# A change to a kernel

A Trainium2 kernel in Tile. Each change is traced through the code before it is run; then its result is given, and at the end why.

## The inputs

From the reference program:

~~~python
D_MODEL = 1024
BATCH = 1
SEQ = 1024
DEPTH = 1
D_MIX = D_MODEL
EPS = 1e-6
NEG = -1e30
FORCE = 1e6
F_FLOOR = 1e-30
NSA_HEADS = 8
NSA_KV_GROUPS = 2
NSA_HD = 64
CMP_LEN = 32
CMP_STRIDE = 16
CMP_HID = 256
SEL_BLOCK = 64
SEL_TOPK = 16
SEL_QBLOCK = 32
WINDOW = 512
WIN_QBLOCK = 128
HG_HEADS = 4
HG_DK = 128
HG_DV = 128
HG_CHUNK = 64
D_FF = 2752
NSA_WIDTH = NSA_HEADS * NSA_HD
HG_WIDTH = HG_HEADS * HG_DV
KV_W = NSA_KV_GROUPS * NSA_HD
IN_SIZES = (NSA_WIDTH, KV_W, KV_W, KV_W, KV_W, KV_W, KV_W, NSA_HEADS * 3,
            HG_HEADS * HG_DK, HG_HEADS * HG_DK, HG_WIDTH, HG_WIDTH)
IN_COLS = sum(IN_SIZES)
IN_SPLITS = tuple(int(v) for v in np.cumsum(IN_SIZES)[:-1])
kernel_name = "hymba_nsa_hgrn2_macaron_alibi"
_drawn_inputs = setup_inputs
def setup_inputs(seed: int = 0) -> dict:
    key = jax.random.key(seed)
    ks = jax.random.split(key, 20)
    nrm = lambda k, shape, s: jax.random.normal(k, shape, jnp.float32) * s
    gain = lambda k, shape: 1.0 + 0.02 * jax.random.normal(k, shape, jnp.float32)
    L = DEPTH
    return {
        "x": jax.random.normal(ks[0], (BATCH, SEQ, D_MODEL), jnp.float32),
        "ffn1_norm": gain(ks[1], (L, D_MODEL)),
        "ffn1_w_gu": nrm(ks[2], (L, D_MODEL, 2 * D_FF), D_MODEL ** -0.5),
        "ffn1_w_down": nrm(ks[3], (L, D_FF, D_MODEL), D_FF ** -0.5),
        "mix_norm": gain(ks[4], (L, D_MODEL)),
        "w_in": nrm(ks[5], (L, D_MODEL, IN_COLS), D_MODEL ** -0.5),
        "cmp_pos_k": nrm(ks[6], (L, CMP_LEN, NSA_HD), 0.02),
        "cmp_pos_v": nrm(ks[7], (L, CMP_LEN, NSA_HD), 0.02),
        "cmp_k_w1": nrm(ks[8], (L, CMP_LEN * NSA_HD, CMP_HID), (CMP_LEN * NSA_HD) ** -0.5),
        "cmp_k_w2": nrm(ks[9], (L, CMP_HID, NSA_HD), CMP_HID ** -0.5),
        "cmp_v_w1": nrm(ks[10], (L, CMP_LEN * NSA_HD, CMP_HID), (CMP_LEN * NSA_HD) ** -0.5),
        "cmp_v_w2": nrm(ks[11], (L, CMP_HID, NSA_HD), CMP_HID ** -0.5),
        "hgrn_lower_bound": nrm(ks[12], (L, HG_HEADS * HG_DK), 0.1),
        "hgrn_out_norm": gain(ks[13], (L, HG_DV)),
        "w_out": nrm(ks[14], (L, D_MIX, D_MODEL), D_MIX ** -0.5),
        "ffn2_norm": gain(ks[15], (L, D_MODEL)),
        "ffn2_w_gu": nrm(ks[16], (L, D_MODEL, 2 * D_FF), D_MODEL ** -0.5),
        "ffn2_w_down": nrm(ks[17], (L, D_FF, D_MODEL), D_FF ** -0.5),
        "final_norm": gain(ks[18], (D_MODEL,)),
    }
def setup_inputs(seed=0):
    import zlib
    import numpy as np
    out = dict(_drawn_inputs(seed))
    spreads = {}
    factors = {'ffn1_norm': 5.719,
     'mix_norm': 4.62,
     'cmp_pos_k': 200.0,
     'cmp_pos_v': 200.0,
     'hgrn_out_norm': 19.886,
     'ffn2_norm': 21.707,
     'final_norm': 24.589}
    for name, (base, spread) in spreads.items():
        noise = np.random.default_rng([zlib.crc32(name.encode()), seed]).standard_normal(out[name].shape)
        drawn = base * np.exp(spread * noise) if base else spread * noise
        out[name] = __import__('jax').numpy.asarray(drawn.astype(out[name].dtype))
    for name, factor in factors.items():
        out[name] = (out[name] * factor).astype(out[name].dtype)
    return out
~~~

## The kernel

This version passes the check below. Parts that the changes do not touch are left out, as marked.

~~~python
import math
from contextlib import ExitStack
import numpy as np
import concourse.bass as bass
import concourse.tile as tile
from concourse import mybir
F32 = mybir.dt.float32
F32R = mybir.dt.float32r
I32 = mybir.dt.int32
U8 = mybir.dt.uint8
BF = mybir.dt.bfloat16
AF = mybir.ActivationFunctionType
OP = mybir.AluOpType
# ... lines 14 to 19 stand in the diff
MAGIC = float(0x5F3759DF)
def gu_cols(j):
    n = min(128, FF - j * 128)
# ... lines 23 to 29 stand in the diff
TILED = {"ffn1_w_gu": GU, "w_in": WIN, "w_out": WOUT, "ffn2_w_gu": GU}
def offsets(spec):
    at, o = {}, 0
    for k, cols in spec.items():
        n = sum(b - a for a, b in cols)
        at[k] = o, n
        o += n * D
    return at
def tiled(w, spec):
    out = []
    for cols in spec.values():
        t = np.concatenate([w[:, a:b] for a, b in cols], axis=1)
        out.append(t.reshape(KT, 128, -1).transpose(1, 0, 2).reshape(-1))
    return np.concatenate(out)
def layout(inputs):
# ... lines 45 to 48 left out
    a["gt"] = np.concatenate([a[k][0].reshape(KT, 128).T for k in ("ffn1_norm", "mix_norm", "ffn2_norm")], axis=1)
# ... lines 50 to 52 left out
class Net:
# ... lines 54 to 57 left out
    def wsrc(self, name, key):
        o, n = self.off[name][key]
        return self.i[name][o:o + n * D].rearrange("(p k c) -> p k c", p=128, k=KT)
    def nm(self, s):
        self.n += 1
        return f"{s}_{self.n}"
    def consts(self, ctx):
        tc, nc = self.tc, self.nc
        c = self.cp = ctx.enter_context(tc.tile_pool(name="const", bufs=1))
# ... lines 67 to 73 left out
        self.gb = self.cp.tile([128, D], F32, name=self.nm("gb"), tag="gb")
        self.nc.sync.dma_start(out=self.gb[:], in_=ap.to_broadcast([128, D]))
    def load_gains_t(self):
        self.gt = self.cp.tile([128, 3 * KT], F32, name="gt")
        self.nc.scalar.dma_start(out=self.gt[:], in_=self.i["gt"])
    def banks(self, ctx, **tags):
        self.ps = ctx.enter_context(self.tc.tile_pool(name=self.nm("ps"), bufs=1, space=PSUM, reuse_waits="tile"))
        self.tags = tags
    def bank(self, tag="a"):
        return self.ps.tile([128, 512], F32, name=self.nm("b"), tag=tag, bufs=self.tags[tag])
    def split(self, hi, lo, src, hi_eng="pool", lo_eng="dve"):
        nc = self.nc
        if hi_eng == "pool":
            nc.gpsimd.tensor_scalar(out=hi, in0=src, scalar1=1.0, scalar2=1.0, op0=OP.mult, op1=OP.mult)
        else:
            nc.scalar.activation(out=hi, in_=src, func=AF.Copy)
        eng = nc.gpsimd if lo_eng == "pool" else nc.vector
        eng.tensor_tensor(out=lo, in0=src, in1=hi.bitcast(F32), op=OP.subtract)
    def mm3(self, ps, wh, wl, xh, xl, first, last):
        mm = self.nc.tensor.matmul
        mm(ps, wh, xh, start=first, stop=False)
        mm(ps, wh, xl, start=False, stop=False)
        mm(ps, wl, xh, start=False, stop=last)
    def rsqrt(self, pool, ss, n, count, tag, more=None):
# ... lines 98 to 100 left out
        if more is None:
            nc.vector.tensor_scalar(out=v, in0=ss, scalar1=1.0 / count, scalar2=EPS, op0=OP.mult, op1=OP.add)
        else:
            nc.vector.scalar_tensor_tensor(out=v, in0=ss, scalar=EPS, in1=more, op0=OP.add, op1=OP.add)
        nc.vector.tensor_scalar(out=y.bitcast(I32), in0=v.bitcast(I32), scalar1=-0.5, scalar2=MAGIC,
                                op0=OP.mult, op1=OP.add)
        nc.vector.tensor_scalar(out=u, in0=v, scalar1=-0.5, scalar2=None, op0=OP.mult)
        for _ in range(3):
            if n == 1:
                nc.vector.scalar_tensor_tensor(out=a, in0=y, scalar=y, in1=u, op0=OP.mult, op1=OP.mult)
            else:
                nc.vector.tensor_tensor(out=a, in0=y, in1=y, op=OP.mult)
                nc.vector.tensor_tensor(out=a, in0=a, in1=u, op=OP.mult)
            nc.vector.scalar_tensor_tensor(out=y, in0=a, scalar=1.5, in1=y, op0=OP.add, op1=OP.mult)
# ... lines 115 to 117 left out
    def norm_rows(self, pool, h, half):
# ... lines 119 to 126 left out
        for i in range(4):
            xn = pool.tile([128, D], F32, name=self.nm("xn"), tag="xn", bufs=4)
            if i % 2:
                nc.gpsimd.tensor_scalar(out=xn[:], in0=h[half * 4 + i][:], scalar1=r[i], scalar2=1.0, op0=OP.mult, op1=OP.mult)
            else:
                nc.vector.tensor_scalar(xn[:], h[half * 4 + i][:], r[i], None, op0=OP.mult)
            xs.append(xn)
        return xs
    def norm_cols(self, xs, xh, xl, half, tag, gi):
        nc = self.nc
        for kt in range(KT):
            b = self.bank(tag)
            for i in range(4):
                nc.tensor.transpose(b[:, i * 128:(i + 1) * 128], xs[i][:, kt * 128:(kt + 1) * 128], self.ident[:])
            g = self.gt[:, gi * KT + kt:gi * KT + kt + 1]
            hi = xh[kt // 2][half][:, kt % 2, :]
            nc.scalar.activation(out=hi, in_=b[:], func=AF.Copy, scale=g)
            nc.vector.scalar_tensor_tensor(out=xl[kt // 2][half][:, kt % 2, :], in0=b[:], scalar=g,
                                           in1=hi.bitcast(F32), op0=OP.mult, op1=OP.subtract)
    def normR(self, pool, h, half, ones, R, hr):
# ... lines 147 to 152 left out
        b = self.bank("b") if half else self.b0
        dg = pool.tile([128, 4, 128], F32, name=self.nm("dg"), tag="jk", bufs=1)
        nc.vector.tensor_tensor(out=dg[:], in0=self.ident[:, None, :].to_broadcast([128, 4, 128]),
                                in1=y[:, :, None].to_broadcast([128, 4, 128]), op=OP.mult)
# ... lines 157 to 159 left out
    def splitT(self, raw, X, kt, half, gi):
        nc = self.nc
        kp, e = kt // 2, kt % 2
        nc.sync.dma_start(out=raw[:, e, :], in_=self.i["xt"][kt * 128:kt * 128 + 128, half * 512:half * 512 + 512])
        g = self.gt[:, gi * KT + kt:gi * KT + kt + 1]
        hi = X[0][kp][half][:, e, :]
# ... lines 166 to 174 left out
        for _ in range(9):
            nc.tensor.matmul(b[:], z[:, 128:256], z[:, :512], start=True, stop=True)
    def xt_tiles(self, pool, halves=(0, 1), kps=range(4)):
        t = [[[None, None] for _ in range(4)] for _ in range(2)]
        for half in halves:
            for kp in kps:
                for hl in range(2):
                    t[hl][kp][half] = pool.tile([128, 2, 512], F32R, name=self.nm("xT"), tag="xT", bufs=16)
        return t
    def wtile(self, pool, name, key, todo=None):
        nc, W = self.nc, self.WW
        src = self.wsrc(name, key)
        n = src.shape[2]
        h = pool.tile([128, KT, W], F32R, name=self.nm("wh"), tag="wh", bufs=2)
        l = pool.tile([128, KT, W], F32R, name=self.nm("wl"), tag="wl", bufs=2)
        raw = [pool.tile([128, 4, W], F32, name=self.nm("wr"), tag="wr", bufs=2) for _ in range(2)]
        def part(k0, m, *how):
            k = slice(k0, k0 + m)
            r = raw[k0 // 4][:, k0 % 4:k0 % 4 + m, :n]
            nc.sync.dma_start(out=r, in_=src[:, k])
            self.split(h[:, k, :n], l[:, k, :n], r, *how)
        if todo is None:
            for kh in range(2):
                part(kh * 4, 4)
        else:
            todo += [part]
        return [[t[:, kt, :n] for kt in range(KT)] for t in (h, l)]
    def wpages(self, name, key):
        src = self.wsrc(name, key)
        h, l = [], []
        for kp in range(4):
            raw = self.ap.tile([128, 2, 256], F32, name=self.nm("wr"), tag="kr", bufs=4)
            self.nc.sync.dma_start(out=raw[:], in_=src[:, 2 * kp:2 * kp + 2])
            th, tl = (self.qp.tile([128, 2, 256], F32R, name=self.nm("wq"), tag="qa", bufs=16) for _ in range(2))
            self.split(th[:], tl[:], raw[:])
            h += [th[:, 0, :], th[:, 1, :]]
            l += [tl[:, 0, :], tl[:, 1, :]]
        return h, l
    def gemm_fm(self, ps, w, c0, n, x, half):
        for _ in self.gemm_fm_steps(ps, w, c0, n, x, half):
            pass
    def gemm_fm_steps(self, ps, w, c0, n, x, half):
        for kt in range(KT):
# ... lines 218 to 223 left out
        for kt in range(KT):
# ... lines 225 to 229 left out
    def ffn(self, pool, wp, h, x, name, first, norm=None, early=None, mid=None, njt=22, chunk=2):
        nc = self.nc
        w_down = self.i[name + "_w_down"][0]
        for j0 in range(0, njt, chunk):
            js = list(range(j0, min(j0 + chunk, njt)))
            HT = {}
            DW = {}
            w = dict(first) if j0 == 0 else {}
            def evac(j, half, g, u):
# ... lines 239 to 245 left out
                hh = pool.tile([128, 512], F32R, name=self.nm("hh"), tag="ht", bufs=8)
                hl = n == 128 and pool.tile([128, 512], F32R, name=self.nm("hl"), tag="ht", bufs=8)
# ... lines 248 to 280 left out
            for ch in range(2):
                for j in js:
                    n = min(128, FF - j * 128)
                    raw = pool.tile([128, 512], F32, name=self.nm("dr"), tag="dr", bufs=3)
# ... lines 285 to 292 left out
            for tt in range(NT):
                if mid and tt == 4 and j0 + chunk >= njt:
                    mid()
                for ch in range(2):
                    b = self.bank("b")
                    c0 = (tt % 4) * 128
                    for j in js:
                        n = min(128, FF - j * 128)
                        hh, hl = HT[j, tt // 4]
# ... lines 302 to 310 left out
        for _ in self.gemm_tm_steps(ps, w, n, x, tt):
            pass
    def gemm_tm_steps(self, ps, w, n, x, tt):
        half, c0 = tt // 4, (tt % 4) * 128
        for kt in range(KT):
# ... lines 316 to 324 left out
    def mixer_consts(self, tp):
        nc, c = self.nc, self.cp
        tmp = tp.tile([128, 4, 128], F32, name="ctmp", tag="sg", bufs=2)
# ... lines 328 to 347 left out
        nc.vector.tensor_tensor(out=e[:], in0=lb[:], in1=lb[:], op=OP.subtract)
        nc.scalar.activation(out=e[:], in_=e[:], func=AF.Exp)
        nc.vector.reciprocal(out=r[:], in_=e[:])
        nc.vector.tensor_tensor(out=e[:], in0=e[:], in1=r[:], op=OP.mult)
        self.lb = c.tile([128, 4], F32, name="lbv")
        self.lb1 = c.tile([128, 4], F32, name="lb1")
        nc.vector.tensor_tensor(out=self.lb[:], in0=e[:], in1=e[:], op=OP.subtract)
        nc.vector.tensor_scalar(self.lb1[:], self.lb[:], -1.0, 1.0, op0=OP.mult, op1=OP.add)
        self.onorm = c.tile([128, 1], F32, name="onorm")
        nc.sync.dma_start(out=self.onorm[:], in_=self.i["hgrn_out_norm"].rearrange("o d -> d o"))
    def hgrn_proj(self, p, wp, x, hh, u):
        nc = self.nc
        w = self.wtile(wp, "w_in", ("qf", hh))
        for half in range(2):
            t = u[half]
            b = self.bank()
            yield from self.gemm_fm_steps(b[:], w, 0, 128, x, half)
            q = t["q"] = p.tile([128, 512], F32, name=self.nm("q"), tag="qfk", bufs=12)
            nc.scalar.activation(out=q[:], in_=b[:], func=AF.Sigmoid)
            nc.vector.tensor_tensor(out=q[:], in0=b[:], in1=q[:], op=OP.mult)
            b = self.bank()
            yield from self.gemm_fm_steps(b[:], w, 128, 128, x, half)
# ... lines 370 to 372 left out
            nc.scalar.activation(out=k[:], in_=b[:], func=AF.Sigmoid, scale=-1.0)
            nc.vector.tensor_scalar(f[:], f[:], self.lb1[:, hh:hh + 1], self.lb[:, hh:hh + 1], op0=OP.mult, op1=OP.add)
            nc.vector.tensor_scalar(f[:], f[:], 1e-30, None, op0=OP.max)
            nc.vector.tensor_scalar(k[:], k[:], self.lb1[:, hh:hh + 1], None, op0=OP.mult)
        w = self.wtile(wp, "w_in", ("vg", hh))
        for half in range(2):
# ... lines 379 to 381 left out
            for c in range(4):
                b = self.bank()
                self.gemm_tm(b[:, :256], w, 256, x, half * 4 + c)
                nc.scalar.activation(out=g[:, c, :], in_=b[:, 128:256], func=AF.Sigmoid)
                nc.vector.tensor_tensor(out=g[:, c, :], in0=b[:, 128:256], in1=g[:, c, :], op=OP.mult)
                nc.scalar.activation(out=v[:, c, :], in_=b[:, 0:128], func=AF.Copy)
                yield
    def hgrn_unit(self, p, t, half, states, mo):
# ... lines 390 to 392 left out
        A = p.tile([128, 4, 128], F32, name=self.nm("A"), tag="A", bufs=2)
        ft = p.tile([128, 512], F32, name=self.nm("ft"), tag="ft", bufs=2)
        def score(m=128):
            b = self.bank("b")
# ... lines 397 to 408 left out
        nc.vector.tensor_tensor(out=q[:], in0=q[:], in1=f[:], op=OP.mult)
        nc.vector.tensor_tensor(out=A[:], in0=b, in1=bc(self.ident), op=OP.mult)
        F, o = f[:], 0
        for l in range(7):
# ... lines 413 to 418 left out
            nc.vector.tensor_tensor(out=qv, in0=qv, in1=F2[:, :, 0:1].to_broadcast([128, n, m]), op=OP.mult)
            nc.vector.tensor_tensor(out=kv, in0=kv, in1=F2[:, :, 1:2].to_broadcast([128, n, m]), op=OP.mult)
            nc.vector.tensor_tensor(out=ft[:, o:o + n], in0=F2[:, :, 0], in1=F2[:, :, 1], op=OP.mult)
            if m < 32:
                nc.vector.copy_predicated(out=A[:], mask=bc(self.lev[l]), data=b)
            else:
                for i in range(0, 128, 2 * m):
                    sl = slice(i, i + m), slice(None), slice(i + m, i + 2 * m)
                    nc.scalar.activation(out=A[sl], in_=b[sl], func=AF.Copy)
            F = ft[:, o:o + n]
            o += n
            yield
        b = self.bank("b")
# ... lines 432 to 434 left out
        KTt = p.tile([128, 4, 128], F32, name=self.nm("KT"), tag="KT", bufs=2)
        nc.scalar.activation(out=KTt[:], in_=b[:].rearrange("p (c t) -> p c t", c=4), func=AF.Copy)
        yield
        nst = 4 if half == 0 else 3
        ub = self.bank("b")
        for c in range(nst):
            mm(ub[:, c * 128:c * 128 + 128], KTt[:, c, :], v[:, c, :], start=True, stop=True)
        for c in range(nst):
            ns = p.tile([128, 128], F32, name=self.nm("st"), tag="st", bufs=8)
# ... lines 444 to 446 left out
            else:
                nc.vector.scalar_tensor_tensor(out=ns[:], in0=states[-1][:], scalar=F[:, c:c + 1], in1=us,
                                               op0=OP.mult, op1=OP.add)
            states.append(ns)
        sts = states[half * 4:half * 4 + 4]
        yield
        ob = self.bank("b")
        for c in range(4):
            s = slice(c * 128, c * 128 + 128)
            mm(ob[:, s], A[:, c, :], v[:, c, :], start=True, stop=sts[c] is None)
            if sts[c] is not None:
                mm(ob[:, s], q[:, s], sts[c][:], start=False, stop=True)
        yield
# ... lines 460 to 463 left out
                                 accum_out=ss[:, c:c + 1])
        r = self.rsqrt(p, ss[:], 4, 128, "hr")
        for c in range(4):
            nc.vector.scalar_tensor_tensor(out=o4[:, c, :], in0=ob[:, c * 128:c * 128 + 128], scalar=r[:, c:c + 1],
                                           in1=g[:, c, :], op0=OP.mult, op1=OP.mult)
        yield
        b = self.bank("b")
        for c in range(4):
# ... lines 472 to 493 stand in the diff
        self.vcm = sp.tile([64, 2, 64], F32, name="vcm")
        nc.vector.tensor_scalar(self.kch[:, :, 63], self.ident[:, 0:2], 0.0, None, op0=OP.mult)
        nc.vector.tensor_scalar(self.kcl[:, 63:64], self.ident[:, 0:1], 0.0, None, op0=OP.mult)
# ... lines 497 to 503 stand in the diff
            for par in range(2):
                for ih in range(2):
                    for g in range(2):
                        pb = slice(par * 64, par * 64 + 64)
                        src = v[g * 64:g * 64 + 64, par::2, ih:ih + 63]
                        pc = posT[pb, s * 16 + ih * 8:s * 16 + ih * 8 + 8]
                        nc.vector.tensor_tensor(out=fl[pb, ih * 8:ih * 8 + 8, g, :], in0=src,
                                                in1=pc[:, :, None].to_broadcast([64, 8, 63]), op=OP.add)
                yield
            hb = [self.bank("b") for _ in range(2)]
            for i in range(0, 16, 2):
                w1t = p.tile([128, 2, 256], F32, name=self.nm("w1"), tag="kr", bufs=4)
                nc.sync.dma_start(out=w1t[:], in_=w1[:, i:i + 2, :])
                for ii in range(2):
                    for m in range(2):
# ... lines 519 to 525 stand in the diff
            if s == 0:
                b = self.bank("b")
                for m in range(2):
                    mm(b[:64, :126], w2t[:, m, :], hid[:, m, :], start=m == 0, stop=m == 1)
                for g in range(2):
                    src = b[0:64, g * 63:g * 63 + 63]
                    for r in range(2):
                        nc.vector.tensor_copy(out=self.kch[r * 64:r * 64 + 64, g, :63], in_=src)
                    nc.vector.tensor_tensor(out=self.kcl[g * 64:g * 64 + 64, :63], in0=src,
                                            in1=self.kch[0:64, g, :63].bitcast(F32), op=OP.subtract)
            else:
                b = self.bank("b")
                for g in range(2):
                    for m in range(2):
                        mm(b[:63, g * 64:g * 64 + 64], hid[:, m, g * 63:g * 63 + 63], w2t[:, m, :],
# ... lines 541 to 543 left out
    def att_proj_kv(self, p, wp, x):
        nc = self.nc
        w = self.wtile(wp, "w_in", "v")
        self.vraw = p.tile([128, 8, 256], F32, name="vraw", tag="vraw")
        self.gate = p.tile([128, 8, 24], F32, name="gate")
        for tt in range(8):
            b = self.bank()
            self.gemm_tm(b[:, :280], w, 280, x, tt)
            nc.scalar.activation(out=self.vraw[:, tt, :], in_=b[:, :256], func=AF.Copy)
            nc.scalar.activation(out=self.gate[:, tt, :], in_=b[:, 256:280], func=AF.Sigmoid)
            yield
        w = self.wtile(wp, "w_in", "k")
        self.kraw = [[None, None], [None, None]]
        for s in range(2):
            for half in range(2):
                b = self.bank()
                yield from self.gemm_fm_steps(b[:], w, s * 128, 128, x, half)
# ... lines 561 to 586 stand in the diff
        nc.gpsimd.iota(d[:], pattern=[[1, 1024]], base=-896, channel_multiplier=-1,
                       allow_small_or_imprecise_dtypes=True)
        nc.gpsimd.affine_select(out=d[:], in_=d[:], pattern=[[-1, 1024]], base=896, channel_multiplier=1,
                                compare_op=OP.is_ge, fill=-1e30)
        self.dsel = d
        d = p.tile([128, 640], F32, name="dwin")
        nc.gpsimd.iota(d[:], pattern=[[1, 640]], base=-512, channel_multiplier=-1,
                       allow_small_or_imprecise_dtypes=True)
        nc.gpsimd.affine_select(out=d[:], in_=d[:], pattern=[[-1, 640]], base=512, channel_multiplier=1,
                                compare_op=OP.is_ge, fill=-1e30)
        nc.gpsimd.affine_select(out=d[:], in_=d[:], pattern=[[1, 640]], base=-1, channel_multiplier=-1,
                                compare_op=OP.is_ge, fill=-1e30)
        self.dwin = d
        d = p.tile([128, 120], F32, name="dcmp")
        nc.gpsimd.iota(d[:], pattern=[[16, 120]], base=31 - 16 * 56, channel_multiplier=-1,
                       allow_small_or_imprecise_dtypes=True)
        nc.gpsimd.affine_select(out=d[:], in_=d[:], pattern=[[-16, 120]], base=16 * 56 - 31, channel_multiplier=1,
                                compare_op=OP.is_ge, fill=-1e30)
        self.dcmp = d
# ... lines 606 to 629 stand in the diff
        h = g * 4 + hh
        slope = 2.0 ** -(h + 1)
# ... lines 632 to 638 stand in the diff
        def seg(ka, kl, w, dst, tab, mi):
            b = self.bank()
            mm(b[:, :w], qa[:, qc], ka, start=True, stop=False)
            mm(b[:, :w], qa[rows, qc], kl, start=False, stop=True)
            br, j = mi
            out = st[:, br:br + 1] if j == 0 else st[:, 9 + br:10 + br]
            nc.vector.tensor_tensor_reduce(out=dst, in0=b[:, :w], in1=tab, op0=OP.add, op1=OP.max, scale=slope,
                                           scalar=-3.0e38 if j == 0 else st[:, br:br + 1], accum_out=out)
            return out
        mx = []
        for br, s in ((1, 0), (2, 1)):
            k0 = 0 if s == 0 else lo
            j = 0
            for half in range(2):
                a, e = max(k0, half * 4), min(qb + 1, half * 4 + 4)
# ... lines 654 to 657 left out
                if s == 0:
                    dst, tab = P1[:, a * 128:e * 128], self.dsel[:, 896 + (a - qb) * 128:896 + (e - qb) * 128]
                else:
                    dst = P2[:, (a - lo) * 128:(e - lo) * 128]
                    tab = self.dwin[:, 512 + (a - qb) * 128:512 + (e - qb) * 128]
                m = seg(self.KA[s, g, half][:, kc], self.KL[s, half][rows, kc], w, dst, tab, (br, j))
                j += 1
            mx.append((br, m))
        m = seg(self.kch[:, g, :], self.kcl[rows, :], 64, P2[:, 640:704], self.dcmp[:, 56 - 8 * qb:120 - 8 * qb], (0, 0))
        mx.append((0, m))
        for br, m in mx:
            nc.vector.tensor_scalar(st[:, 3 + br:4 + br], m, -1.0, None, op0=OP.mult)
        rng = {1: P1[:, :(qb + 1) * 128], 2: P2[:, :(qb + 1 - lo) * 128], 0: P2[:, 640:704]}
        for br in (1, 2, 0):
            nc.scalar.activation(out=rng[br], in_=rng[br], func=AF.Exp, bias=st[:, 3 + br:4 + br],
                                 accum_out=st[:, 6 + br:7 + br])
        nc.vector.reciprocal(out=st[:, 6:9], in_=st[:, 6:9])
        for br in (1, 2, 0):
            nc.gpsimd.tensor_scalar(out=rng[br], in0=rng[br], scalar1=st[:, 6 + br:7 + br],
                                    scalar2=self.gate[:, qb, h * 3 + br:h * 3 + br + 1], op0=OP.mult, op1=OP.mult)
        return P1, P2
    def att_pv(self, p, g, qb, Ps, raw, M):
        nc = self.nc
        mm = nc.tensor.matmul
        lo = max(0, qb - 4)
        v = self.vraw
        blocks = [(0, kb * 128, 128, v[:, kb, g * 64:g * 64 + 64]) for kb in range(qb + 1)]
        blocks += [(1, (kb - lo) * 128, 128, v[:, kb, 128 + g * 64:192 + g * 64]) for kb in range(lo, qb + 1)]
        blocks += [(1, 640, 63, self.vcm[:63, g, :])]
        O = self.bank("o")
        ts = []
        def pv(n):
            i, c, w, v = blocks[n]
            pb = slice(n % 2 * 64, n % 2 * 64 + 64)
            mm(O[pb], v, ts[n][:w], start=n < 2, stop=n >= len(blocks) - 2, tile_position=(0, n % 2 * 64))
        parts = 0
        for n, (i, c, w, v) in enumerate(blocks):
            if n * 4 >= parts * len(blocks):
                parts += 1
                yield
            b = self.bank("b")
            for hh in range(4):
                nc.tensor.transpose(b[:w, hh * 128:hh * 128 + 128], Ps[hh][i][:, c:c + w], self.ident[:])
            t = p.tile([128, 512], F32, name=self.nm("pt"), tag="pt", bufs=5)
            self.evac += 1
            if self.evac % 5 < 3:
                nc.scalar.activation(out=t[:w], in_=b[:w], func=AF.Copy)
            else:
                nc.vector.tensor_copy(out=t[:w], in_=b[:w])
            ts.append(t)
            if n % 2 and n > 2:
                pv(n - 3)
                pv(n - 2)
        for n in range(len(blocks) // 2 * 2 - 2, len(blocks)):
            pv(n)
        tmp = p.tile([64, 4, 128], F32, name=self.nm("ot"), tag="ot", bufs=2)
        nc.scalar.activation(out=tmp[:], in_=O[64:128].rearrange("p (h q) -> p h q", h=4), func=AF.Copy)
        qc = slice((qb % 4) * 128, (qb % 4) * 128 + 128)
        for e in range(2):
            t = tmp[:, e::2, :]
            o = raw[e * 64:e * 64 + 64, :, qc]
            nc.vector.tensor_tensor(out=o, in0=O[0:64].rearrange("p (h q) -> p h q", h=4)[:, e::2, :], in1=t, op=OP.add)
        if M:
            self.split(M[0][:, :, qc], M[1][:, :, qc], raw[:, :, qc])
    def wout(self, p, M, half, hspill):
        nc = self.nc
        mm = nc.tensor.matmul
        for cq in range(4):
            c = slice(cq * 256, cq * 256 + 256)
            w = self.wpages("w_out", cq)
            for tt in range(half * 4, half * 4 + 4):
                r = p.tile([128, 256], F32, name=self.nm("res"), tag="res", bufs=4)
                row = hspill[tt * 128:(tt + 1) * 128, c]
                nc.sync.dma_start(out=r[:], in_=row)
                b = self.bank("w")
                for _ in self.gemm_tm_steps(b[:, :256], w, 256, M, tt):
                    yield
                nc.vector.tensor_tensor(out=r[:], in0=b[:, :256], in1=r[:], op=OP.add)
                nc.sync.dma_start(out=row, in_=r[:])
def body(ctx, tc, ins, out):
    nc = tc.nc
    net = Net(tc, ins, out)
    net.consts(ctx)
    net.WW = 280
    x = ins["x"][0]
    hspill = ctx.enter_context(tc.tile_pool(name="spill", bufs=1, space=DRAM)).tile([S, D], F32, name="hspill")
    pool = lambda c, name, side=None: c.enter_context(tc.tile_pool(name=name, bufs=1, side=side, reuse_waits="tile"))
    def banks(c=[None], **tags):
        if c[0] is not None:
            c[0].close()
        c[0] = ExitStack()
# ... lines 749 to 751 left out
    xp = net.xp = pool(ctx, "xp")
    cw = ExitStack()
    wp = pool(cw, "wp1")
    with ExitStack() as cf:
        hp = pool(cf, "h1", "right")
        np_ = pool(cf, "n1", "right")
        pp = pool(cf, "f1", "right")
        h = [hp.tile([128, D], F32, name=f"h{tt}") for tt in range(NT)]
        ld = lambda tt: nc.sync.dma_start(out=h[tt][:], in_=x[tt * 128:(tt + 1) * 128, :])
        X = net.xt_tiles(xp)
# ... lines 762 to 767 left out
        raws = lambda: [np_.tile([128, 2, 512], F32, name=net.nm("xn"), tag="xn", bufs=4) for _ in range(4)]
        raw, todo = raws(), []
        w = {0: net.wtile(wp, "ffn1_w_gu", 0, todo)}
        for kt in range(KT):
            net.splitT(raw[kt // 2], X, kt, 0, 0)
            if kt % 2 == 0:
                todo[0](kt, 2, "act")
        w[1] = net.wtile(wp, "ffn1_w_gu", 1)
        for tt in range(4):
            ld(tt)
        raw = raws()
        for kt in range(KT):
            net.splitT(raw[kt // 2], X, kt, 1, 0)
        for tt in range(4, NT):
            ld(tt)
        Y = {}
        def mid():
            Y["w"] = net.wtile(wp, "w_in", "c")
            Y["x"] = net.xt_tiles(xp)
            net.normT(np_, Y["x"][0], Y["x"][1], h, 0, "a", 1)
        net.ffn(pp, wp, h, X, "ffn1", w, (R, hr, lambda half: net.normR(np_, h, half, ones[:], R, hr)),
                lambda: net.mixer_consts(pp), mid)
        wc, X = Y["w"], Y["x"]
        net.normT(np_, X[0], X[1], h, 1, "b", 1)
        for tt in range(NT):
            nc.sync.dma_start(out=hspill[tt * 128:(tt + 1) * 128, :], in_=h[tt][:])
    mohg = {}
    with ExitStack() as cm:
        mop = pool(cm, "mo", "right")
        sp = pool(cm, "small", "right")
        ap_ = net.ap = pool(cm, "att", "right")
# ... lines 799 to 805 stand in the diff
                    dense = net.hgrn_proj(hg, wp, X, hh, u) if hh < 4 else net.att_proj_kv(ap_, wp, X)
                    for _ in chain:
                        next(dense, None)
                    for _ in dense:
                        pass
# ... lines 811 to 866 stand in the diff
        for kp in range(4):
            m_tiles(kp, 1)
        for kp in (2, 3):
            net.split(M[0][kp][1][:], M[1][kp][1][:], mohg[kp - 2, 1][:], "act")
        h = [None] * NT
        def h_tiles(p, tts):
            for tt in tts:
                h[tt] = p.tile([128, D], F32, name=f"g{tt}")
                nc.sync.dma_start(out=h[tt][:], in_=hspill[tt * 128:(tt + 1) * 128, :])
        h_tiles(pool(ctx, "h2a"), range(4, 8))
        for tt in range(4, 8):
            c = slice(tt * 128 - 512, tt * 128 - 384)
            for kp in range(2):
                net.split(M[0][kp][1][:, :, c], M[1][kp][1][:, :, c], raw[kp, 1][:, :, c], "act")
        X = net.xt_tiles(xp, (0,))
        for cq in range(4):
            for tt in range(4, 8):
                if tt == 4:
                    w2 = net.wtile(wp, "w_out", cq + 1) if cq < 3 else net.wtile(wp, "ffn2_w_gu", 0)
                b = net.bank()
                net.gemm_tm(b[:, :256], w, 256, M, tt)
                hv = h[tt][:, cq * 256:cq * 256 + 256]
                nc.vector.tensor_tensor(out=hv, in0=b[:, :256], in1=hv, op=OP.add)
                if tt == 4 and cq == 1:
                    xs = net.norm_rows(np_, h, 0)
                if tt == 4 and cq == 2:
                    net.norm_cols(xs, X[0], X[1], 0, "b", 2)
            w = w2
            if cq == 0:
                cq_.close()
                h_tiles(pool(ctx, "h2b"), range(4))
                np_ = pool(ctx, "n2")
    t = net.xt_tiles(xp, (1,))
    for hl in range(2):
        for kp in range(4):
            X[hl][kp][1] = t[hl][kp][1]
    pp = pool(ctx, "f2", "right")
    net.normT(np_, X[0], X[1], h, 1, "b", 2)
    order = range(NT)
    net.ffn(pp, wp, h, X, "ffn2", {0: w})
    net.load_gain(ins["final_norm"][None, :])
    for n, tt in enumerate(order):
# ... lines 909 to 912 left out
        for i, c in enumerate(cols):
            junk = np_.tile([128, D], BF, name=net.nm("jk"), tag="jk", bufs=1)
            nc.scalar.activation(out=junk[:, c], in_=h[tt][:, c], func=AF.Square, scale=D ** -0.5,
                                 accum_out=ss[:, i:i + 1])
            if not last:
                nc.gpsimd.tensor_tensor(out=y[:, c], in0=h[tt][:, c], in1=net.gb[:, c], op=OP.mult)
        r = net.rsqrt(pp, ss[:, 0:1], 1, 1, "rs", ss[:, 1:2] if last else None)
        for c in cols:
            if n < 4:
                nc.scalar.activation(out=y[:, c], in_=y[:, c], func=AF.Copy, scale=r)
            elif not last:
                nc.gpsimd.tensor_scalar(out=y[:, c], in0=y[:, c], scalar1=r, scalar2=1.0, op0=OP.mult, op1=OP.mult)
            else:
                nc.vector.scalar_tensor_tensor(out=y[:, c], in0=h[tt][:, c], scalar=r, in1=net.gb[:, c],
                                               op0=OP.mult, op1=OP.mult)
            nc.sync.dma_start(out=out[0, tt * 128:(tt + 1) * 128, c], in_=y[:, c])
    banks.__defaults__[0][0].close()
def kernel(**inputs):
# ... lines 931 to 938 left out
    with tile.TileContext(nc) as tc:
        with ExitStack() as ctx:
# ... lines 941 to 943 left out
~~~

## The check

Each version is built for the chip and then run in the instruction-level simulator with its race detector on. The run must end, and the outputs must be finite and agree with the reference within bounds. A version can fail by a data race, a semaphore race, a deadlock, NaN or inf, wrong values, a read of memory that it has not written, or a refusal by the build. The simulator fills memory that was never written with NaN and refuses most reads of bytes that still belong to an earlier tile. Tile gives a tile its slot at its first write; tiles of one tag take their slots in the order in which the code first writes them, while other ready work may be reordered; a deadlock over slots is found when the kernel is built. The race detector takes semaphore waits and drains, with what follows from them, as order. Queue order serves between TensorE's matmuls and transposes, except in the row-tile case below; on another engine it does not order a compute instruction's write after an earlier compute instruction's read, whatever the distance. It also counts as data races, when nothing orders them, two engines on one PSUM bank and 32-partition quadrant, reads included; two matmuls from different row tiles of one tiling mode into one bank and quadrant; and two Pool instructions in which different Q7 cores both read or both write the same 16 partitions, the cores being counted from each operand's start partition. A wait on an engine's compute instruction covers its earlier compute instructions. Most reads of SBUF or PSUM bytes last written under another tensor's name are refused, padding included.

## Change 1, to the kernel above

~~~diff
--- before.py
+++ after.py
@@ -14,6 +14,7 @@
 PSUM = bass.MemoryType.PSUM
 DRAM = bass.MemoryType.DRAM
 S, D, FF = 1024, 1024, 2752
+MO = 4
 NT = S // 128
 KT = D // 128
 EPS = 1e-6
@@ -23,7 +24,7 @@
     return [(j * 128, j * 128 + n), (FF + j * 128, FF + j * 128 + n)]
 GU = {j: gu_cols(j) for j in range(22)}
 WIN = {"c": [(512, 768)], "v": [(896, 1024), (1152, 1304)], "k": [(768, 896), (1024, 1152)]}
-WIN.update({("q", g): [(g * 256, g * 256 + 256)] for g in range(2)})
+WIN.update({("q", i): [(i * 128, i * 128 + 128)] for i in range(4)})
 WIN.update({("qf", i): [(1304 + 128 * i, 1432 + 128 * i), (1816 + 128 * i, 1944 + 128 * i)] for i in range(4)})
 WIN.update({("vg", i): [(2328 + 128 * i, 2456 + 128 * i), (2840 + 128 * i, 2968 + 128 * i)] for i in range(4)})
 WOUT = {c: [(c * 256, c * 256 + 256)] for c in range(4)}
@@ -472,22 +473,22 @@
             nc.tensor.transpose(b[:, c * 128:c * 128 + 128], o4[:, c, :], self.ident[:])
         nc.scalar.activation(out=mo, in_=b[:], func=AF.Copy, scale=self.onorm[:, 0:1])
         yield
-    def compress(self, p, mop, sp, w, x):
+    def compress(self, p, hg, mop, sp, w, x):
         nc = self.nc
         mm = nc.tensor.matmul
-        raw = [mop.tile([128, 1024], F32, name=self.nm("cr"), tag="mo", bufs=4) for _ in range(2)]
+        raw = [mop.tile([128, 1024], F32, name=self.nm("cr"), tag="mo", bufs=MO) for _ in range(2)]
         for half in range(2):
             for s, r in enumerate(raw):
                 b = self.bank()
                 self.gemm_fm(b[:], w, s * 128, 128, x, half)
                 nc.scalar.activation(out=r[:, half * 512:half * 512 + 512], in_=b[:], func=AF.Copy)
         yield
-        pos = p.tile([32, 128], F32, name="pos")
+        pos = hg.tile([32, 128], F32, name="pos", tag="st", bufs=8)
         nc.sync.dma_start(out=pos[0:16, :], in_=self.i["cmp_pos_k"][0].rearrange("(i l) d -> i (l d)", l=2))
         nc.sync.dma_start(out=pos[16:32, :], in_=self.i["cmp_pos_v"][0].rearrange("(i l) d -> i (l d)", l=2))
         b = self.bank("b")
         nc.tensor.transpose(b[:, :32], pos[:], self.ident[:32, :32])
-        posT = p.tile([128, 32], F32, name="posT")
+        posT = hg.tile([128, 32], F32, name="posT", tag="st", bufs=8)
         nc.vector.tensor_copy(out=posT[:], in_=b[:, :32])
         self.kch = sp.tile([128, 2, 64], F32R, name="kch")
         self.kcl = sp.tile([128, 64], F32R, name="kcl")
@@ -497,7 +498,7 @@
         for s in range(2):
             w1 = self.i["cmp_v_w1" if s else "cmp_k_w1"][0].rearrange("(i p) c -> p i c", p=128)
             w2 = self.i["cmp_v_w2" if s else "cmp_k_w2"][0].rearrange("(m p) c -> p m c", p=128)
-            w2t = p.tile([128, 2, 64], F32, name=self.nm("w2"), tag="w2", bufs=2)
+            w2t = hg.tile([128, 2, 64], F32, name=self.nm("w2"), tag="st", bufs=8)
             nc.sync.dma_start(out=w2t[:], in_=w2)
             fl = p.tile([128, 16, 2, 63], F32, name=self.nm("fl"), tag="vraw")
             v = raw[s][:].rearrange("p (c l) -> p l c", l=16)
@@ -519,7 +520,7 @@
                         mm(hb[m][:, :126], w1t[:, ii, m * 128:m * 128 + 128], fl[:, i + ii, :, :],
                            start=i + ii == 0, stop=i + ii == 15)
                 yield
-            hid = p.tile([128, 2, 126], F32, name=self.nm("hid"), tag="hid")
+            hid = hg.tile([128, 2, 126], F32, name=self.nm("hid"), tag="A", bufs=2)
             for m in range(2):
                 nc.scalar.activation(out=hid[:, m, :], in_=hb[m][:, :126], func=AF.Gelu_apprx_tanh)
             yield
@@ -561,26 +562,29 @@
                 r = p.tile([128, 512], F32, name=self.nm("kr"), tag="kr", bufs=4)
                 nc.scalar.activation(out=r[:], in_=b[:], func=AF.Copy)
                 self.kraw[s][half] = r
-    def att_proj_q(self, p, wp, x):
-        nc = self.nc
-        self.QA = {}
-        for g in range(2):
-            w = self.wtile(wp, "w_in", ("q", g))
-            for half in range(2):
-                for m in range(2):
-                    b = self.bank()
-                    self.gemm_fm(b[:], w, m * 128, 128, x, half)
-                    for e in range(2):
-                        h = g * 4 + m * 2 + e
-                        sc = 2.0 ** (h - 2)
-                        t = p.tile([128, 512], F32R, name=self.nm("qa"), tag="qa", bufs=16)
-                        hi = t[g * 64:g * 64 + 64, :]
-                        lo = t[64 - g * 64:128 - g * 64, :]
-                        src = b[e * 64:e * 64 + 64, :]
-                        nc.scalar.activation(out=hi, in_=src, func=AF.Copy, scale=sc)
-                        nc.vector.scalar_tensor_tensor(out=lo, in0=src, scalar=sc, in1=hi.bitcast(F32),
-                                                       op0=OP.mult, op1=OP.subtract)
-                        self.QA[h, half] = t
+    def att_proj_q(self, p, wp, x, half, tag):
+        nc = self.nc
+        for i in range(4):
+            g, m = i // 2, i % 2
+            w = self.wtile(wp, "w_in", ("q", i))
+            b = self.bank(tag)
+            for kt in range(KT):
+                self.mm3(b[:], w[0][kt], w[1][kt], x[0][kt // 2][half][:, kt % 2, :], x[1][kt // 2][half][:, kt % 2, :],
+                         kt == 0, kt == KT - 1)
+                if kt < KT - 1:
+                    yield
+            for e in range(2):
+                h = g * 4 + m * 2 + e
+                sc = 2.0 ** (h - 2)
+                t = p.tile([128, 512], F32R, name=self.nm("qa"), tag="qa", bufs=16)
+                hi = t[g * 64:g * 64 + 64, :]
+                lo = t[64 - g * 64:128 - g * 64, :]
+                src = b[e * 64:e * 64 + 64, :]
+                nc.scalar.activation(out=hi, in_=src, func=AF.Copy, scale=sc)
+                nc.vector.scalar_tensor_tensor(out=lo, in0=src, scalar=sc, in1=hi.bitcast(F32),
+                                               op0=OP.mult, op1=OP.subtract)
+                self.QA[h, half] = t
+            yield
     def att_tables(self, p):
         nc = self.nc
         d = self.cp.tile([128, 1024], F32, name="dsel", tag="gb")
@@ -606,24 +610,19 @@
         gv = self.gate[:, 0, :]
         nc.gpsimd.affine_select(out=gv.rearrange("p (h b) -> p h b", b=3)[:, :, 0], in_=gv.rearrange("p (h b) -> p h b", b=3)[:, :, 0],
                                 pattern=[[0, 8]], base=-31, channel_multiplier=1, compare_op=OP.is_ge, fill=0.0)
-    def att_kv(self, p):
-        nc = self.nc
-        self.KA = {}
-        self.KL = {}
-        self.evac = 0
+    def att_kv(self, p, half):
+        nc = self.nc
         for s in range(2):
-            for half in range(2):
-                self.KL[s, half] = p.tile([128, 512], F32R, name=self.nm("kl"), tag="kl", bufs=4)
+            self.KL[s, half] = p.tile([128, 512], F32R, name=self.nm("kl"), tag="kl", bufs=2)
         for g in range(2):
             pb = slice(g * 64, g * 64 + 64)
-            for half in range(2):
-                for s in range(2):
-                    r = self.kraw[s][half][pb, :]
-                    ka = self.KA[s, g, half] = p.tile([128, 512], F32R, name=self.nm("ka"), tag="ka", bufs=8)
-                    nc.scalar.activation(out=ka[pb, :], in_=r, func=AF.Copy)
-                    nc.vector.tensor_copy(out=ka[64 - g * 64:128 - g * 64, :], in_=r)
-                    nc.vector.tensor_tensor(out=self.KL[s, half][pb, :], in0=r, in1=ka[pb, :].bitcast(F32),
-                                            op=OP.subtract)
+            for s in range(2):
+                r = self.kraw[s][half][pb, :]
+                ka = self.KA[s, g, half] = p.tile([128, 512], F32R, name=self.nm("ka"), tag="ka", bufs=4)
+                nc.scalar.activation(out=ka[pb, :], in_=r, func=AF.Copy)
+                nc.vector.tensor_copy(out=ka[64 - g * 64:128 - g * 64, :], in_=r)
+                nc.vector.tensor_tensor(out=self.KL[s, half][pb, :], in0=r, in1=ka[pb, :].bitcast(F32),
+                                        op=OP.subtract)
     def att_soft(self, p, g, qb, hh):
         nc = self.nc
         mm = nc.tensor.matmul
@@ -632,7 +631,12 @@
         qa = self.QA[h, qb // 4]
         qc = slice((qb % 4) * 128, (qb % 4) * 128 + 128)
         rows = slice(g * 64, g * 64 + 64)
-        P1 = self.xp.tile([128, 1024], F32, name=self.nm("P"), tag="xT", bufs=16)
+        if qb >= 4:
+            P1 = self.xp.tile([128, 1024], F32, name=self.nm("P"), tag="xT", bufs=16)
+        else:
+            if hh % 2 == 0:
+                self.P1 = self.xp.tile([128, 2, 512], F32, name=self.nm("P"), tag="xT", bufs=16)
+            P1 = self.P1[:, hh % 2, :]
         P2 = p.tile([128, 704], F32, name=self.nm("P2"), tag="P2", bufs=8)
         st = p.tile([128, 12], F32, name=self.nm("sm"), tag="sm", bufs=8)
         lo = max(0, qb - 4)
@@ -799,7 +803,7 @@
         with cw:
             with ExitStack() as ch:
                 hg = pool(ch, "hg", "right")
-                chain = net.compress(ap_, mop, sp, wc, X)
+                chain = net.compress(ap_, hg, mop, sp, wc, X)
                 next(chain)
                 for hh in range(5):
                     u = [{}, {}]
@@ -811,56 +815,68 @@
                     if hh < 4:
                         if hh % 2 == 0:
                             for half in range(2):
-                                mohg[hh // 2, half] = mop.tile([128, 2, 512], F32, name=f"mohg{hh}{half}", tag="mo", bufs=4)
+                                mohg[hh // 2, half] = mop.tile([128, 2, 512], F32, name=f"mohg{hh}{half}", tag="mo", bufs=MO)
                         states = [None]
                         chain = zip(*[net.hgrn_unit(hg, u[half], half, states, mohg[hh // 2, half][:, hh % 2, :])
                                       for half in range(2)])
-            cq_ = ExitStack()
-            qp = net.qp = pool(cq_, "q", "right")
-            net.att_proj_q(qp, wp, X)
-        ck = ExitStack()
-        kp = pool(ck, "k", "right")
-        net.att_kv(kp)
+        cq_, ck, ca, cw = (ExitStack() for _ in range(4))
+        qp = net.qp = pool(cq_, "q", "right")
+        wp = pool(cw, "wq")
+        net.WW = 128
+        net.QA, net.KA, net.KL, net.evac = {}, {}, {}, 0
+        dense = net.att_proj_q(qp, wp, X, 0, "a")
+        net.att_kv(pool(ck, "k0", "right"), 0)
+        sp2 = pool(ca, "soft", "right")
+        net.att_tables(sp2)
+        for _ in dense:
+            pass
         banks(a=3, b=3, o=1, w=1)
+        dense = net.att_proj_q(qp, wp, X, 1, "w")
         M = [[[None, None] for _ in range(4)] for _ in range(2)]
         def m_tiles(kp, half):
             t = net.xt_tiles(xp, (half,), (kp,))
             for hl in range(2):
                 M[hl][kp][half] = t[hl][kp][half]
-        with ExitStack() as ca:
-            sp2 = pool(ca, "soft")
-            net.att_tables(sp2)
-            pv, wo = None, None
-            raw = {}
-            for half in range(2):
-                for qb in range(4 * half, 4 * half + 4):
-                    for g in range(2):
-                        Ps = []
-                        for hh in range(4):
-                            Ps.append(net.att_soft(sp2, g, qb, hh))
-                            if wo:
-                                next(wo, None)
-                            if pv and hh:
+        pv = None
+        raw = {}
+        for half in range(2):
+            if half:
+                cw.close()
+                kp1 = pool(cw, "k1")
+                net.att_kv(kp1, 1)
+            for qb in range(4 * half, 4 * half + 4):
+                for g in range(2):
+                    Ps = []
+                    for hh in range(4):
+                        Ps.append(net.att_soft(sp2, g, qb, hh))
+                        next(dense, None)
+                        if pv and hh:
+                            next(pv, None)
+                            if hh == 1:
                                 next(pv, None)
-                                if hh == 1:
-                                    next(pv, None)
-                        for _ in pv or ():
-                            pass
-                        if (g, half) not in raw:
-                            if half == 0:
-                                m_tiles(g, 0)
-                                m_tiles(2 + g, 0)
-                                net.split(M[0][2 + g][0][:], M[1][2 + g][0][:], mohg[g, 0][:])
-                            elif g == 0:
-                                wo = net.wout(sp2, M, 0, hspill)
-                            raw[g, half] = mop.tile([128, 2, 512], F32, name=f"ao{g}{half}", tag="mo", bufs=4)
-                        pv = net.att_pv(sp2, g, qb, Ps, raw[g, half], None if half else [M[hl][g][0] for hl in range(2)])
-            for _ in wo:
-                pass
-            w = net.wpages("w_out", 0)
-            for _ in pv:
-                pass
+                    for _ in pv or ():
+                        pass
+                    if (g, half) not in raw:
+                        if half == 0:
+                            m_tiles(g, 0)
+                        elif g == 0:
+                            for i in range(2):
+                                m_tiles(2 + i, 0)
+                                net.split(M[0][2 + i][0][:], M[1][2 + i][0][:], mohg[i, 0][:])
+                            dense = net.wout(kp1, M, 0, hspill)
+                        raw[g, half] = mop.tile([128, 2, 512], F32, name=f"ao{g}{half}", tag="mo", bufs=MO)
+                    pv = net.att_pv(sp2, g, qb, Ps, raw[g, half], None if half else [M[hl][g][0] for hl in range(2)])
+            if half == 0:
+                for _ in dense:
+                    pass
+        for _ in dense:
+            pass
+        w = net.wpages("w_out", 0)
+        for _ in pv:
+            pass
+        ca.close()
         ck.close()
+        cw.close()
         banks(a=4, b=4)
         wp = pool(ctx, "wp3")
         net.WW = 256
~~~

### Trace

1. Hunks in order.
- `MO = 4` names a constant. `WIN` splits the two 256-column q entries into four of 128.
- `compress` gains `hg`. `pos`, `posT` and `w2t` move to hg tag "st" (8 slots), and `hid` moves to hg tag "A" (2 slots). `raw` keeps tag "mo" with `bufs=MO`.
- `att_proj_q` becomes a generator per half, with a bank tag and 128-column weights.
- `att_kv` works per half: "kl" has 2 slots, "ka" 4.
- `att_soft` packs two P1 tiles into one xT tile when qb < 4.
- body gets new pools (wq, k0, k1), and soft moves to the right side. The q projection of half 1 and then `wout` share `dense`. The mohg splits of half 0 move to half 1, g 0.

2. Weights. The columns 0..511 of q were `g * 256 + m * 128`; now `i * 128` with `g, m = i // 2, i % 2`. For i = 3 that is 384..511, g 1, m 1, the same columns. `offsets` and `tiled` both walk the spec, so the layout follows. `net.WW = 128` matches n = 128, so the tiles [128, 8, 128] are filled whole.

3. Tags in hg. "st" tiles are [128,128] fp32, 512 bytes. `w2t` is 2*64*4 = 512 and `pos` is 128*4 = 512, so neither enlarges the slot. `posT` and both `w2t` are first written before any state of head 0, whose chain starts after the compress chain ends. That is 4 of 8 slots. `hid` is 1008 bytes against 2048 for "A", with s = 0 and s = 1 taking one slot each. These moves close.

4. Are q tiles ready when read? `dense` for half 0 is drained before the softmax loop. Each i yields 7 times in the kt loop and once at its end, 8 in all, so half 1 needs 32 steps. The half-0 loop has 4 qb * 2 g * 4 hh = 32 calls to `next(dense, None)`, and `for _ in dense: pass` drains the rest. `QA[h, 1]` exists before qb 4. `KA[s, g, 1]` and `KL[s, 1]` come from `att_kv(kp1, 1)` at the start of half 1, while qb < 4 reads only half 0. `kraw` is in `ap_`, which is still open.

5. Packed P1: for hh 0 a tile [128,2,512] is made, and `self.P1[:, hh % 2, :]` gives a 2-D view of 512 columns. The greatest width for qb = 3 is 4*128 = 512, which fits exactly. `att_pv` slices `Ps[hh][i][:, c:c + w]` up to column 512. Indices are in range.

6. Space in half 0, in bytes per partition, from visible tiles:
- xT 16*4096 = 65536; qa 16*2048 = 32768; mo 16384.
- att: vraw 8192, gate 768, kr 8192 = 17152. small: 512+256+512 = 1280.
- k0: 4096+8192 = 12288. wq: 8192+8192+4096 = 20480.
- soft: 22528+512+10240+4096+2560+480 = 40416.
- Sum: 206304. The Trainium skill puts about 208 KiB as usable, which leaves about 6,500 bytes for the constants. Of these gb takes 4096; part of `consts` is left out, so the total cannot be closed. It looks tight but plausible.

7. Tag "mo", 4 slots, first writes in code order: cr0, cr1, mohg(0,0), mohg(0,1), mohg(1,0), mohg(1,1), ao00, ao10, ao01, ao11. The two cr tiles are last read in the compress chain, so mohg(1,0) and mohg(1,1) take their slots. After the last head all four slots hold mohg tiles.

8. Does any mohg tile free a slot for ao00? `mohg[i, 1]` is read only near the end, by `net.split(M[0][kp][1][:], M[1][kp][1][:], mohg[kp - 2, 1][:], "act")`. `mohg[0, 0]` and `mohg[1, 0]` are read by `net.split(M[0][2 + i][0][:], M[1][2 + i][0][:], mohg[i, 0][:])`, which now sits under `elif g == 0` of half 1. Formerly this split preceded each `raw[g, half]` in half 0. Now ao00's first write, the final `tensor_tensor(out=o, ...)` of the pv for qb 0, g 0, stands in the code before any reader that would release a slot.

9. Could the scheduler pull the split forward, since its input is ready? The split first writes M[hl][2][0], tiles of tag "xT". Tiles of one tag are first written in code order. Earlier in that order stand M[hl][0][0], first written by `self.split(M[0][:, :, qc], M[1][:, :, qc], raw[:, :, qc])` inside `att_pv`, whose source is ao00. So:
- ao00's first write needs the slot of mohg(0,0) or mohg(1,0).
- that slot needs the split into M[.][2][0], or M[.][3][0] after it.
- that first write must follow the first write of M[.][0][0].
- that one reads ao00.
The cycle is closed on every schedule.

10. A second cycle confirms it. O has one bank, `o=1`. Its release needs the DVE add that writes ao00. Without it the pv of qb 0, g 1 cannot write O. Its P tiles can still be transposed, but "pt" has 5 slots released only by the pv matmuls, and later qb jam there, holding xT slots. The P tiles of qb 4, g 0 also precede M[.][2][0] in xT order.

11. Remaining places. Projection of half 1 uses bank "w" (1 buffer), and `wout` takes it only after `dense` is drained. `cw.close()` ends wq after the last q weights are read, then k1 opens on the left; `wout` puts "res" there and finishes before `cw.close()`. On the right, soft closes before k0, in stack order. New engine operands keep kinds already legal: ScalarE and VectorE read PSUM and write SBUF.

12. Weighing: steps 7 to 9 give a slot cycle independent of timing, found when the kernel is built. The space sum of step 6 is the only rival and seems to fit. The forecast is a deadlock over the "mo" slots at ao00.

Verdict before the run: it deadlocks (chance of passing: 3 in 100).

### Result

The version deadlocked.

~~~text
DeadlockException: Deadlock detected!
Tile gb_2683_17188 (needed by I-17189, InstDMACopy from kernel.py::76) is waiting for a slot of tag 'gb' of pool 'const' (bufs=1); all of that tag's slots are held by dsel_8057.
Tile ao00_8367 (needed by I-8511, InstTensorTensor from kernel.py::723) is waiting for a slot of tag 'mo' of pool 'mo' (bufs=4); all of that tag's slots are held by mohg00_5515, mohg01_5516, mohg20_6781, mohg21_6782.
Tile b_1166_8567 (needed by I-8568, InstMatmult from kernel.py::645) is waiting for a slot of tag 'a' of pool 'ps_1087' (bufs=3); all of that tag's slots are held by b_1154_8521, b_1164_8559, b_1165_8563.
Tile b_1167_8584 (needed by I-8661, InstMatmult from kernel.py::696) is waiting for a slot of tag 'o' of pool 'ps_1087' (bufs=1); all of that tag's slots are held by b_1128_8423.
Tile res_1602_10449 (needed by I-10450, InstDMACopy from kernel.py::735) is waiting for a slot of tag 'res' of pool 'k1' (bufs=4); all of that tag's slots are held by res_1470_9858, res_1495_9975, res_1530_10142, res_1555_10259.
Tile wq_1459_9836 (needed by I-9838, InstTensorScalarPtr from kernel.py::88) is waiting for a slot of tag 'qa' of pool 'q' (bufs=16); all of that tag's slots are held by qa_1064_8111, qa_1065_8114, qa_1071_8152, qa_1072_8155, qa_1078_8193, qa_1079_8196, qa_1085_8234, qa_1086_8237, qa_1144_8493, qa_1145_8496, qa_1215_8802, qa_1216_8805, qa_1292_9142, qa_1293_9145, qa_1377_9512, qa_1378_9515.
Tile wr_1590_10425 (needed by I-10426, InstDMACopy from kernel.py::208) is waiting for a slot of tag 'kr' of pool 'att' (bufs=4); all of that tag's slots are held by wr_1458_9834, wr_1461_9840, wr_1464_9846, wr_1467_9852.
If the tiles on a line above must be live at the same time, raise bufs= for their tag or give some of them another tag.
  line 955, in kernel: with tile.TileContext(nc) as tc:
~~~

## Trying a fix

Steps 7 to 9 found this fault: ao00_8367 waits at the add on line 723, while tag 'mo' (bufs=4) is held by mohg00, mohg01, mohg20 and mohg21. Returning each half-0 split beside its `raw` frees a slot without the 8192 bytes that MO = 6 would add.

~~~diff
--- before.py
+++ after.py
@@ -860,8 +860,7 @@
                         if half == 0:
                             m_tiles(g, 0)
+                            m_tiles(2 + g, 0)
+                            net.split(M[0][2 + g][0][:], M[1][2 + g][0][:], mohg[g, 0][:])
                         elif g == 0:
-                            for i in range(2):
-                                m_tiles(2 + i, 0)
-                                net.split(M[0][2 + i][0][:], M[1][2 + i][0][:], mohg[i, 0][:])
                             dense = net.wout(kp1, M, 0, hspill)
                         raw[g, half] = mop.tile([128, 2, 512], F32, name=f"ao{g}{half}", tag="mo", bufs=MO)
~~~

Each split now precedes its ao tile and frees one of the four mo slots. The risk is xT: eight X tiles of half 1 plus eight M tiles fill all 16, so the P tile of qb 1, g 1 waits until the q projection releases X. That projection needs no P tile, so it can run ahead. Space is unchanged. A data race or space fault hidden by the deadlock remains possible, but a pass is likely. Chance of passing: 77 in 100.

The patched version passed the check.

The run confirms that the restored order frees mo slots in time and that xT still finds slots; it does not show how far the q projection ran ahead, and the patched version was not run on a chip. The patch cures the fault for the check. It gives up the deferral of the half-0 `mohg` splits, whose four xT tiles are now filled earlier. `MO = 6` is another place, but step 6 leaves only about 6,500 bytes.

## Why change 1 failed

The rule is the stated one on slots: tiles of one tag are first written in code order, and a slot is free only after the last use of its tile. Before the change, the split of `mohg[g, 0]` stood ahead of `raw[g, half]` in half 0 and wrote its xT tiles ahead of `M[hl][g][0]`, so it waited for nothing that read the new tile.

On a chip. The build stops while the instructions are being ordered, so no program exists and nothing reaches a chip.

The trace in hindsight. Steps 7 to 9 decided it, and the message names the same waiter and the same holders. Recounted, the 206304 bytes, the about 6,500 left, the 32 generator steps and the 4 of 8 "st" slots all hold. Step 6 stayed open because part of `consts` is left out; the patched version, with the same tile sizes and slot counts, passed, so space is no fault there. Step 10's block on "o" appears in the message; its jam of later qb on "pt", holding xT slots, is false. The pv of qb 0, g 1 has three blocks for five "pt" slots, since the matmuls of g 0 release its own. The P tiles of qb 1, g 0 come behind `M[hl][0][0]` in the xT order, so they are never first written and no later qb reaches "pt".

To carry over. When a change delays the last read of tiles in a full tag, check whether the next tile of that tag is first written earlier, and whether the delayed reader's own outputs queue, in their tag, behind something that needs that tile.
